# A change to a kernel

A Trainium2 kernel in raw Bass. Each change is traced through the code before it is run; then its result is given, and at the end why.

## The inputs

From the reference program:

~~~python
D_MODEL = 1024
BATCH = 1
SEQ = 256
DEPTH = 1
MEM_LEN = 256
GLA_HEADS = 4
GLA_DK = 64
GLA_DV = 128
GLA_RANK = 16
GLA_TAU = 16.0
GLA_CHUNK = 64
GLA_QK = GLA_HEADS * GLA_DK
GLA_V = GLA_HEADS * GLA_DV
FOX_HEADS = 4
FOX_HD = 128
FOX_W = FOX_HEADS * FOX_HD
FOX_BLOCK = 128
MEM_HEADS = 4
MEM_HD = 128
MEM_W = MEM_HEADS * MEM_HD
N_BRANCH = 3
BRANCH_W = 512
D_FF = -(-8 * D_MODEL // (3 * 256)) * 256
EPS = 1e-6
IN_SIZES = (GLA_QK, GLA_QK, GLA_V, GLA_V, GLA_RANK,
            FOX_W, FOX_W, FOX_W, FOX_HEADS,
            MEM_W,
            N_BRANCH * D_MODEL)
IN_WIDTH = sum(IN_SIZES)
IN_OFFSETS = tuple(int(o) for o in np.cumsum(IN_SIZES)[:-1])
DEPTH_2 = 2
N_MIXERS = 2
NORM_EPS = 1e-6
NEG = -1e30
D_FF_2 = 4 * D_MODEL
RET_HEADS = 4
RET_DK = D_MODEL // RET_HEADS
RET_DV = 2 * RET_DK
RET_CHUNK = 128
RET_THETA = 10000.0
RET_IN = 2 * RET_HEADS * RET_DK + 2 * RET_HEADS * RET_DV
MOBA_HEADS = 8
MOBA_DH = D_MODEL // MOBA_HEADS
MOBA_BLOCK = 256
def setup_inputs(seed=0):
    out = dict(first_inputs(seed))
    for name, value in second_inputs(seed + 1).items():
        if name != "x":
            out[name + "_2"] = value
    return out
def setup_inputs(seed=0):
    import zlib
    import numpy as np
    out = dict(_drawn_inputs(seed))
    spreads = {}
    factors = {'g_gla_out': 35.448,
     'b_fox_f': 26.056,
     'g_fox_q': 104.588,
     'g_fox_k': 107.333,
     'g_mem': 8.0,
     'g_mem_q': 8.0,
     'g_mem_k': 8.0,
     'ln_mlp_post_1_2': 21.488,
     'b_gla_a': 3.072,
     'g_ffn': 8.0,
     'ln_mix_post_0_2': 42.184,
     'ln_mlp_pre_0_2': 37.408,
     'ln_mlp_post_0_2': 40.816,
     'ln_mix_pre_1_2': 3.489,
     'ln_mix_post_1_2': 44.016,
     'ln_mix_pre_0_2': 4.31,
     'ln_mlp_pre_1_2': 8.0}
    for name, (base, spread) in spreads.items():
        noise = np.random.default_rng([zlib.crc32(name.encode()), seed]).standard_normal(out[name].shape)
        drawn = base * np.exp(spread * noise) if base else spread * noise
        out[name] = __import__('jax').numpy.asarray(drawn.astype(out[name].dtype))
    for name, factor in factors.items():
        out[name] = (out[name] * factor).astype(out[name].dtype)
    return out
~~~

## The kernel

This version passes the check below. Parts that the changes do not touch are left out, as marked.

~~~python
from contextlib import ExitStack
import numpy as np
import concourse.bass as bass
from concourse import mybir
F32 = mybir.dt.float32
F32R = mybir.dt.float32r
U32 = mybir.dt.uint32
EXP_AND_LN = 6
ALU = mybir.AluOpType
ACT = mybir.ActivationFunctionType
AX = mybir.AxisListType
P = 128
TOK = 256
D = 1024
DK = D // P
C = 512
# ... lines 17 to 22 left out
HD = 128
# ... lines 24 to 26 left out
BRANCHES = ["mem", "gla", "fox"]
# ... lines 28 to 30 left out
    def unit(name, widths):
        U[name] = len(U)
        G[name] = len(kts)
        kts.extend(widths)
# ... lines 35 to 69 left out
RET_QK = ["ret0", "ret2", "ret1", "ret3"]
# ... lines 71 to 88 left out
IN_COLS = {"gqk": 0, "gv": 512, "gg": 1024, "fq": 1552, "fk": 2064, "fv": 2576, "mq": 3092}
GATE_COL = {"gla": 3604, "fox": 3604 + D, "mem": 3604 + 2 * D}
BRANCH_ROW = {"gla": 0, "fox": 1, "mem": 2}
def plan_aux():
    plan, used = {}, [0] * 4
    def use(name, banks, first=0):
        for b, bank in enumerate(banks):
            used[bank] += 1
            plan[(name, first + b)] = (bank, used[bank])
    use("memT", [0, 1, 2, 3])
    use("xT", [0, 1, 2, 3])
    use("small", [0])
# ... lines 101 to 113 stand in the diff
    use("cs", [3, 0])
    use("o", [1, 2])
    use("msc", [0, 1, 2, 3])
    use("mpT", [0, 1, 2, 3])
    use("moT", [0, 1, 2, 3])
    use("fqT", [0, 1])
    use("fkT", [2, 3])
    use("gyT", [0, 1])
# ... lines 122 to 217 left out
def build(nc, wstream, x_in, mem_in, cpack, gpack, wsmall, w_a2, b_a, b_fox, b_gate, post, rett, mobat, dmask, out):
    ctx = ExitStack()
    with ctx:
# ... lines 221 to 229 left out
        xTh, xTl = xT[:, :, 0, :], xT[:, :, 1, :]
# ... lines 231 to 240 left out
        foxr = at("foxr", [8, P], R + 14)
        fox_line = nc.dram_tensor("fox_line", (8, P), F32, kind="Internal").ap()
        gla_e = at("gla_e", [P, 4, 2, 256], R + 16)
        MK = at("MK", [P, 2, C], R + 24)
        MQ = at("MQ", [P, 2, C], R + 28)
        GQK = at("GQK", [P, 2, C], R + 32)
# ... lines 247 to 252 left out
        GV = at("GV", [P, 2, C], R + 44)
# ... lines 254 to 262 left out
        mqT = at("mqT", [P, 4, TOK], R + 52)
        mkT = at("mkT", [P, 4, TOK], R + 56)
# ... lines 265 to 321 left out
        def K(name, a=0, b=None):
            o, w = CONST[name]
            return cst[:, o + a:o + (w if b is None else b)]
        def gcol(name, k=0):
            o, _ = GAIN_COLS[name]
            return gains[:, o + k:o + k + 1]
        def S(name, a=0, b=None):
            o, w = SCAL[name]
            return sc[:, o + a:o + (w if b is None else b)]
# ... lines 331 to 338 left out
        def sem(name):
            if name not in sems:
                sems[name] = ctx.enter_context(nc.semaphore(name))
            return sems[name]
# ... lines 343 to 363 left out
        SQUARED = {"p3": "x3", "p5": "x5"}
# ... lines 365 to 368 left out
        def wait_aux(eng, name, b=0):
            k, n = AUX[(name, b)]
            eng.wait_ge(aux_ready[k], n)
            return aux[k]
        def wait_read(eng, name, b=0):
            k, n = AUX[(name, b)]
            eng.wait_ge(aux_free[k], n)
        def free(ins, name, b=0):
            return ins.then_inc(aux_free[AUX[(name, b)][0]], 1)
# ... lines 378 to 404 left out
        def _(pool):
            def power(key, n):
                pool.wait_ge(sem("norm_var"), NORMS[key])
                nc.gpsimd.tensor_tensor(S(f"{key}_rstd", 0, n), S(f"{key}_var", 0, n),
                                        K("minus_half").broadcast_to([P, n]), ALU.pow).then_inc(sem("norm_rstd"), 1)
            def per_head(rows):
                return rows[:, :, :].rearrange("p t (h d) -> p (t h) d", d=HD)
            def times_head(rows, key):
                pool.wait_ge(sem("norm_rstd"), NORMS[key])
                v = per_head(rows)
                return nc.gpsimd.tensor_tensor(v, v, S(f"{key}_rstd").unsqueeze(2).broadcast_to([P, 8, HD]), ALU.mult)
            def head_norm(key, unit, rows, before):
                wait_drained(pool, unit, 1)
                if before:
                    pool.wait_ge(sem("norm_var"), NORMS[before])
                nc.gpsimd.tensor_tensor(sq[:, :, :], rows[:, :, :], rows[:, :, :], ALU.mult).then_inc(sem(f"{key}_sq"), 1)
                power(key, 8)
                times_head(rows, key).then_inc(sem(f"{key}_unit"), 1)
# ... lines 423 to 432 left out
            wait_drained(pool, "gqk", 1)
            wait_read(pool, "cum")
            wait_read(pool, "suf")
            for e in range(3):
                nc.gpsimd.tensor_tensor(gla_e[:, 1 + e, :, :], gla_e[:, 1 + e, :, :],
                                        GQK[:, :, 0:256] if e == 0 else GQK[:, :, 256:512],
                                        ALU.mult).then_inc(sem("gla_in"), 1)
            wait_read(pool, "foxT")
            pool.dma_start(fox_line, foxr[:, :]).then_inc(sem("fox_out"), 16)
# ... lines 442 to 447 left out
            nc.gpsimd.tensor_tensor(GG[:, :, :], GG[:, :, :], gexp[:, :, :], ALU.mult).then_inc(sem("gg_silu"), 1)
# ... lines 449 to 454 left out
            pool.wait_ge(sem("norm_var"), NORMS["mq"])
            nc.gpsimd.tensor_tensor(sq[:, :, :], go[:, :, :], go[:, :, :], ALU.mult).then_inc(sem("go_sq"), 1)
            power("go", 8)
            pool.wait_ge(sem("gg_silu"), 1)
            nc.gpsimd.tensor_tensor(GG[:, :, :], go[:, :, :], GG[:, :, :], ALU.mult).then_inc(sem("go_gated"), 1)
# ... lines 460 to 470 left out
            nc.gpsimd.tensor_tensor(sq[:, :, :], FK[:, :, :], FK[:, :, :], ALU.mult).then_inc(sem("fk_sq"), 1)
# ... lines 472 to 479 left out
            def swiglu(n, count):
                pool.wait_ge(sem("lsig_ready"), count + 2)
                gup = gu[:, n % 2, :, 0:256]
                nc.gpsimd.tensor_tensor(gup, gup, gu[:, n % 2, :, 256:512], ALU.mult).then_inc(sem("ff_prod"), 1)
                pool.wait_ge(sem("ff_prod"), count + 1)
                pool.wait_ge(sem("ff_rec"), count + 1)
                nc.gpsimd.tensor_tensor(gup, gup, fe[:, n % 2, :, :], ALU.mult).then_inc(sem("ff_h"), 1)
# ... lines 487 to 494 left out
            for h in range(4):
                wait_drained(pool, f"ret{8 + h}", 1)
                pool.wait_ge(sem("rg_rec"), h + 1)
                nc.gpsimd.tensor_tensor(RG[:, h, :, :], RG[:, h, :, :], rge[:, :, :], ALU.mult).then_inc(sem("rg_silu"), 1)
# ... lines 499 to 502 left out
            def after_mix(p, xk, nxt):
                for t in range(2):
                    pool.wait_ge(sem(f"{p}_var"), t + 1)
                    nc.gpsimd.tensor_tensor(S(f"{p}_rstd", t, t + 1), S(f"{p}_var", t, t + 1),
                                            K("minus_half"), ALU.pow).then_inc(sem(f"{p}_rstd"), 1)
# ... lines 508 to 519 left out
            def rope(k, unit, rows, key):
# ... lines 521 to 524 left out
                for m, (half, f) in enumerate(((0, cos), (1, sin), (1, cos), (0, sin))):
                    nc.gpsimd.tensor_tensor(btmp[:, m, :, :, :], halves[half], f, ALU.mult).then_inc(sem("rope_part"), 1)
                pool.wait_ge(sem("rope_part"), 4 * k + 4)
                nc.gpsimd.tensor_tensor(halves[0], btmp[:, 0, :, :, :], btmp[:, 1, :, :, :], ALU.subtract).then_inc(sem("rope_half"), 1)
                nc.gpsimd.tensor_tensor(halves[1], btmp[:, 2, :, :, :], btmp[:, 3, :, :, :], ALU.add).then_inc(sem(key), 1)
                pool.wait_ge(sem("rope_half"), k + 1)
                pool.wait_ge(sem(key), k // 2 + 1)
# ... lines 532 to 537 left out
        def _(pe):
# ... lines 539 to 564 left out
            def product(name, operand, before=None, leave=0, bank_free=None):
                th, tl = operand
                for g in range(G[name], GEND[name] - leave):
                    if before and g - G[name] in before:
                        before[g - G[name]]()
                    granule(g % RING, g + 1, th, tl, kts_of(name, g), U[name] % 2, g == G[name], g == GEND[name] - 1,
                            bank_free or bank_read(name))
# ... lines 572 to 590 left out
            def open_aux(name, b=0):
                k, n = AUX[(name, b)]
                if n > 1:
                    pe.wait_ge(aux_free[k], n - 1)
                return aux[k]
            def done(ins, name, b=0):
                ins.then_inc(aux_ready[AUX[(name, b)][0]], 1)
            def turn(name, b, blocks):
                o = open_aux(name, b)
                for at, src in blocks:
                    tr = nc.tensor.transpose(o[0:src.shape[1], at:at + P], src, ident)
                done(tr, name, b)
            def turn_rows(name, rows, b):
                turn(name, b, [(kk * TOK + t * P, rows[:, t, (2 * b + kk) * P:(2 * b + kk + 1) * P])
                               for kk in range(2) for t in range(2)])
# ... lines 606 to 617 left out
            def wait_operand(name, banks):
                for b in banks:
                    wait_read(pe, name, b)
# ... lines 621 to 634 left out
                                    mm = nc.tensor.matmul(bank("mk", t), a[:, 4 * g + j, t * P:(t + 1) * P], w[:, g, j, :],
                                                          start=(g == 0 and j == 0 and q == 0), stop=(g == 1 and j == 3 and q == 2))
# ... lines 637 to 642 left out
            for b in range(4):
# ... lines 644 to 646 left out
                turn_rows("memT", mrows, b)
            keep_warm(2)
            first_unit()
            def turn_x():
                wait_operand("memT", (2, 3))
                pe.wait_ge(sem("x_in"), 16)
                for b in range(4):
                    turn_rows("xT", x, b)
            def narrow():
# ... lines 656 to 658 left out
                o = open_aux("small")
                for k in range(DK):
                    nc.tensor.matmul(o[0:20, :], wsmh[:, k, :], xT[:, k, :, :], start=(k == 0), stop=False, skip_group_check=True)
                    mm = nc.tensor.matmul(o[0:20, 0:TOK], wsml[:, k, :], xTh[:, k, :], start=False, stop=(k == DK - 1),
                                          skip_group_check=True)
                done(mm, "small")
            product("mv", (memTh, memTl), before={0: turn_x, 1: narrow})
            wait_read(pe, "small")
            o = open_aux("rows20")
# ... lines 668 to 671 left out
            done(mm, "rows20")
            def turn_ga():
                pe.wait_ge(sem("ga_rows"), 2)
                turn("gaT", 0, [(t * P, S("ga", 17 * t, 17 * t + 17)) for t in range(2)])
            product("mq", (xTh, xTl), before={1: turn_ga})
            wait_read(pe, "gaT")
            pe.wait_ge(sem("small_in"), 64)
            o = open_aux("z")
# ... lines 680 to 695 stand in the diff
                for t in range(2):
                    mm = nc.tensor.matmul(o[:, t * 256:(t + 1) * 256], K(mat), gla_e[:, 0, t, :], start=True, stop=True)
                done(mm, name)
            o = open_aux("dec")
            for pr in range(2):
                for t in range(2):
# ... lines 702 to 714 stand in the diff
            product("gg", (xTh, xTl))
            wait_read(pe, "gqT")
            wait_read(pe, "gkT")
            of = [open_aux("attn", odd) for odd in range(2)]
            for t in range(2):
                for pr in range(2):
                    at0 = (2 * t + pr) * P
                    for odd in range(2):
# ... lines 723 to 725 left out
                        if t == 1 and pr == 1:
                            done(mm, "attn", odd)
            pe.wait_ge(sem("gla_in"), 3)
            wait_drained(pe, "gv", 1)
            for b, chunks in enumerate(((0, 2), (1,))):
                o = open_aux("cs", b)
                for c in chunks:
                    t, s0 = c // 2, 64 * (c % 2)
                    for h in range(4):
                        r, pr = 64 * (h % 2), h // 2
                        at0 = (c // 2) * 256 + pr * P
                        mm = nc.tensor.matmul(o[r:r + 64, at0:at0 + P], gla_e[s0:s0 + 64, 3, t, 64 * h:64 * h + 64],
                                              GV[s0:s0 + 64, t, h * P:(h + 1) * P], start=True, stop=True)
                done(mm, "cs", b)
            product("fq", (xTh, xTl))
            of = []
            for odd in range(2):
                wait_read(pe, "attn", odd)
                of.append(open_aux("o", odd))
                for t in range(2):
                    for pr in range(2):
                        h, at0 = 2 * pr + odd, (2 * t + pr) * P
                        nc.tensor.matmul(of[odd][:, at0:at0 + P], gattn[:, odd, 2 * t + pr, :], GV[:, t, h * P:(h + 1) * P],
                                         start=(t == 0 and pr == 0), stop=False, skip_group_check=True)
            wait_read(pe, "cs", 0)
            for c in (1, 2, 3):
                t, half = c // 2, c % 2
                i0 = t * P + 64 * half
                for pr in range(2):
                    at0 = (2 * t + pr) * P
                    for odd in range(2):
                        r = 64 * odd
                        mm = nc.tensor.matmul(of[odd][64 * half:64 * half + 64, at0:at0 + P], gqT[r:r + 64, pr, i0:i0 + 64],
                                              state[r:r + 64, c - 1, pr, :], start=False, stop=(half == 1),
                                              skip_group_check=True)
                        if c == 3 and pr == 1:
                            done(mm, "o", odd)
            product("fk", (xTh, xTl))
            def scores(name, h, qT, kT, h0=0, causal=False):
                o = open_aux(name, h + h0)
# ... lines 766 to 768 left out
                                          start=True, stop=True)
                done(mm, name, h + h0)
            def turn_probs(name, h, pr, key, causal=False):
                pe.wait_ge(sem(key), 2 * h + 2)
                turn(name, h, [(ks * TOK + t * P, pr[:, h % 4, t, ks * P:(ks + 1) * P])
                               for ks in range(2) for t in range(2) if not (causal and ks > t)])
            def attend(name, h, v, pT, causal=False):
                o = open_aux(name, h)
                for ks in range(2):
# ... lines 778 to 785 stand in the diff
            def turn_mem():
                for h in range(4):
                    turn_probs("mpT", h, prob, "m_prob")
            product("gate_mem0", (xTh, xTl), before={1: turn_mem})
            wait_drained(pe, "mv", 1)
            for h in range(4):
                wait_read(pe, "mpT", h)
                attend("moT", h, lambda ks: MV[:, ks, h * HD:(h + 1) * HD], mpT)
            pe.wait_ge(sem("fq_unit"), 1)
            for b in range(2):
                turn_rows("fqT", FQ, b)
            pe.wait_ge(sem("fk_unit"), 1)
            for b in range(2):
                turn_rows("fkT", FK, b)
            def turn_gla():
                pe.wait_ge(sem("go_unit"), 1)
                for b in range(2):
                    turn_rows("gyT", GG, b)
            product("gate_gla0", (xTh, xTl), before={1: turn_gla})
            wait_operand("fqT", range(2))
            wait_operand("fkT", range(2))
            for h in range(4):
                o = open_aux("fsc", h)
                nc.tensor.matmul(o[:, 0:P], fqT[:, h, 0:P], fkT[:, h, 0:P], start=True, stop=True)
                mm = nc.tensor.matmul(o[:, TOK:2 * TOK], fqT[:, h, P:TOK], fkT[:, h, :], start=True, stop=True)
                done(mm, "fsc", h)
            product("gate_fox0", (xTh, xTl))
# ... lines 813 to 815 left out
            product("branch_mem0", yT["mem"])
            wait_drained(pe, "fv", 1)
            for h in range(4):
                wait_read(pe, "fpT", h)
                attend("foT", h, lambda ks: FV[:, ks, h * HD:(h + 1) * HD], fpT, causal=True)
# ... lines 821 to 877 left out
            def qk_unit(k):
                name = RET_QK[k]
                for c in range(4):
# ... lines 881 to 887 left out
                    for kt in range(DK):
# ... lines 889 to 891 left out
                        nc.tensor.matmul(o[:, :], Wh[:, g % RING, kt % 4, w], xT[:, kt, :, :], start=(kt == 0), stop=False,
                                         skip_group_check=True)
# ... lines 894 to 960 left out
            def turn_moba(name, rows, key, j):
                pe.wait_ge(sem(key), j + 1)
# ... lines 963 to 998 left out
        def _(act):
# ... lines 1000 to 1010 left out
            def split(g, i=None):
# ... lines 1012 to 1018 left out
                nc.scalar.activation(split_view(Wh, g), weight_view(raw, g), ACT.Copy).then_inc(hi_ready, 1)
            def unit(name, read_out=None, *urgent):
                for g in range(G[name], GEND[name] - 1):
                    split(g + RING)
                if read_out:
                    read_out()
                for step in urgent:
                    step()
                split(GEND[name] - 1 + RING)
            def rows(name, dst, key):
                def go():
                    act.wait_ge(sem("norm_rstd"), NORMS[key])
                    for t in range(2):
                        wait_unit(act, name, t)
                        nc.scalar.activation(dst(t), bank(name, t), ACT.Copy,
                                             scale=S(f"{key}_rstd", t, t + 1)).then_inc(drained["act"], 1)
                return go
            def high(name, b, dst, kts, gain=None):
# ... lines 1037 to 1041 left out
                for j, kt in enumerate(kts):
                    nc.scalar.activation(dst[:, kt, :], o[:, j * TOK:(j + 1) * TOK], ACT.Copy,
                                         scale=gcol(gain, kt)).then_inc(sem(f"{name}_hi"), 1)
            def high_tile(name, t, dst, gain=None):
                for b in (2 * t, 2 * t + 1):
                    o = wait_aux(act, name, b)
                    k0 = 4 * (b - 2 * t)
                    if gain is None:
                        nc.scalar.activation(dst[:, k0:k0 + 4, t * P:(t + 1) * P], o[:, :].rearrange("p (k t) -> p k t", t=P),
                                             ACT.Copy).then_inc(sem(f"{name}_hi"), 1)
                        continue
                    for j in range(4):
                        nc.scalar.activation(dst[:, k0 + j, t * P:(t + 1) * P], o[:, j * P:(j + 1) * P], ACT.Copy,
                                             scale=gcol(gain, k0 + j)).then_inc(sem(f"{name}_hi"), 1)
# ... lines 1056 to 1067 left out
            def square(scratch, src, total, signal, count, scale=1.0):
                if squared:
                    act.wait_ge(*squared.pop())
                nc.scalar.activation(scratch, src, ACT.Square, scale=scale, accum_out=total).then_inc(signal, 1)
                squared.append((signal, count))
            def square_sums(key, rows_of, scratch):
                for t in range(2):
                    square(scratch, rows_of[:, t, :], S(f"{key}_ss", t, t + 1), sem(f"{key}_ss"), t + 1)
            nc.scalar.add_instruction(mybir.InstLoadActFuncSet(name=nc.get_next_instruction_name(), act_func_set_id=EXP_AND_LN,
                                                               engine=mybir.EngineType.Activation))
            def split_half(g, half):
# ... lines 1079 to 1083 left out
                nc.scalar.activation(Wh[:, g, ks, :], raw[:, g, ks, :], ACT.Copy)\
# ... lines 1085 to 1095 left out
            nc.scalar.activation(wsmh[:, :, :], wsm[:, :, :], ACT.Copy).then_inc(sem("wsm_hi"), 1)
            for b in range(4):
                high("xT", b, xTh, (2 * b, 2 * b + 1), "g_mix")
            split(3)
            square_sums("x0", x, junk[:, :])
            unit("mk", rows("mk", lambda t: MK[:, t, :], "mem"))
            def narrow_rows():
                o = wait_aux(act, "small")
                free(nc.scalar.activation(narT[:, :, :], o[0:20, :], ACT.Copy), "small")
            def forget_logs():
                wait_read(act, "rows20")
                link(nc.scalar.activation(S("ffa"), S("ffz"), ACT.Abs))
                link(nc.scalar.activation(S("ffa"), S("ffa"), ACT.Exp, scale=-1.0))
                nc.scalar.activation(S("ffl"), S("ffa"), ACT.Ln, bias=1.0).then_inc(sem("ffl"), 1)
            unit("mv", narrow_rows, rows("mv", lambda t: MV[:, t, :], "mem"))
            forget_logs()
            def ga_turned():
                o = wait_aux(act, "gaT")
                free(nc.scalar.activation(gaT[:, :], o[0:17, 0:TOK], ACT.Copy), "gaT")
            unit("mq", ga_turned, rows("mq", lambda t: MQ[:, t, :], "x0"))
            o = wait_aux(act, "z")
# ... lines 1117 to 1127 stand in the diff
            free(nc.scalar.activation(gla_e[:, 2, :, :], o[:, :], ACT.Exp, scale=-tau), "cum")
            o = wait_aux(act, "suf")
# ... lines 1130 to 1145 stand in the diff
                    wait_unit(act, "gg", t)
                    nc.scalar.activation(gexp[:, t, :], bank("gg", t), ACT.Abs, scale=S("x0_rstd", t, t + 1))
                    nc.scalar.activation(GG[:, t, :], bank("gg", t), ACT.Copy,
                                         scale=S("x0_rstd", t, t + 1)).then_inc(drained["act"], 1)
                wait_drained(act, "gg", 1)
# ... lines 1151 to 1156 stand in the diff
                by_parity = go[:, :, :].rearrange("p t (r q c) -> p t r q c", r=2, q=2)
                free(nc.scalar.activation(by_parity[:, :, :, t, :], o[:, :].rearrange("p (t r c) -> p t r c", t=2, r=2),
                                          ACT.Copy), "o", t)
            unit("fk", rows("fk", lambda t: FK[:, t, :], "x0"))
            def exps(k, name, h, pr, src, nm, total):
                act.wait_ge(sem(f"{k}_max"), h + 1)
                for t in range(2):
                    i = nc.scalar.activation(pr[:, h % 4, t, 0:src(t).shape[1]], src(t), ACT.Exp, bias=nm(t), accum_out=total(t))
                    if name == "msc" and t == 1:
                        free(i, name, h)
# ... lines 1167 to 1172 left out
            unit("fv", rows("fv", lambda t: FV[:, t, :], "x0"))
            def probs_T(name, h, dst, causal=False):
                o = wait_aux(act, name, h)
                if causal:
                    nc.scalar.activation(dst[:, h % 4, 0, :], o[:, 0:TOK], ACT.Copy)
                    i = nc.scalar.activation(dst[:, h % 4, 1, P:TOK], o[:, TOK + P:2 * TOK], ACT.Copy)
                else:
                    i = nc.scalar.activation(dst[:, h % 4, :, :], o[:, :], ACT.Copy)
                free(i, name, h)
            def gate_log(b, n, tiles=(0, 1)):
                def go():
                    k = 3 * n + BRANCHES.index(b)
                    for t in tiles:
# ... lines 1186 to 1188 left out
                        link(nc.scalar.activation(o, o, ACT.Exp, scale=-1.0))
# ... lines 1190 to 1197 left out
            def fq_turned():
                act.wait_ge(sem("q_gains"), 2)
# ... lines 1200 to 1225 left out
            for b in BRANCHES:
                last = BRANCHES.index(b) - 1
# ... lines 1228 to 1237 left out
            def ff(n, i=None):
# ... lines 1239 to 1243 left out
                for t in range(2):
# ... lines 1245 to 1249 left out
                    nc.scalar.activation(fe[:, n % 2, t, :], o[:, 0:256], ACT.Abs,
                                         scale=S("x1_rstd", t, t + 1)).then_inc(sem("ff_abs"), 1)
                    nc.scalar.activation(gu[:, n % 2, t, :], o[:, :], ACT.Copy,
                                         scale=S("x1_rstd", t, t + 1)).then_inc(drained["act"], 1)
                act.wait_ge(sem("ff_abs"), count * 2 + 2)
                nc.scalar.activation(fe[:, n % 2, :, :], fe[:, n % 2, :, :], ACT.Exp, scale=-1.0).then_inc(sem("ff_exp"), 1)
# ... lines 1256 to 1260 left out
            def ff_high(n, i=None):
                k, use = AUX[(f"ffT{n}", 0)]
                act.wait_ge(aux_ready[k], use if i is None else i + use)
                dst = ffTh[:, :, :].rearrange("p (n k) t -> p n k t", k=2)
# ... lines 1265 to 1285 left out
            def rv_high(h):
                def go():
                    act.wait_ge(sem("x2_inv"), 1)
                    for t in range(2):
                        wait_unit(act, RET_V[h], t)
                        nc.scalar.activation(RV[:, h, t, :], bank(RET_V[h], t), ACT.Copy,
                                             scale=S("x2_inv", t, t + 1)).then_inc(sem("rv_hi"), 1)
                return go
            def qk_low(k):
                for c in range(4):
# ... lines 1296 to 1301 left out
                    nc.scalar.activation(rlow[:, c, :], qk_bank(c)[:, TOK:2 * TOK], ACT.Copy).then_inc(sem("qk_low"), 1)
# ... lines 1303 to 1309 left out
            for h in range(4):
                wait_read(act, "rsc", h)
                nc.scalar.activation(rscT[:, h, :], rdm[:, h, :], ACT.Copy).then_inc(sem("rsc_hi"), 1)
            unit(RET_V[3], rv_high(3))
            def gate_rows(h):
                def go():
                    if h:
                        act.wait_ge(sem("rg_silu"), h)
                    for t in range(2):
# ... lines 1319 to 1321 left out
                        nc.scalar.activation(RG[:, h, t, :], o[:, :], ACT.Copy,
                                             scale=S("x2_rstd", t, t + 1)).then_inc(drained["act"], 1)
# ... lines 1324 to 1363 left out
            def down_squares(p, name, n, tiles=(0, 1)):
                for t in tiles:
                    scale = D ** -0.5
                    if p in SQUARED:
                        act.wait_ge(sem("norm_rstd"), NORMS[SQUARED[p]])
                        scale = S(f"{SQUARED[p]}_invs", t, t + 1)
                    wait_unit(act, name, t)
                    square(junk[:, 0:C], bank(name, t), S(f"{p}_ss", 2 * t + n, 2 * t + n + 1), sem(f"{p}_ss"), ss_count(p, n, t),
                           scale=scale)
# ... lines 1373 to 1417 left out
            def bq_turned(j):
                for b in range(2):
                    o = wait_aux(act, f"bqT{j}", b)
                    free(nc.scalar.activation(bqT[:, 4 * j + 2 * b:4 * j + 2 * b + 2, :], o[:, :], ACT.Copy,
                                              scale=float(HD) ** -0.5), f"bqT{j}", b)
# ... lines 1423 to 1461 left out
        def _(dve):
# ... lines 1463 to 1473 left out
            def unit(name, read_out=None, *urgent):
                for g in range(G[name], GEND[name] - 1):
                    split(g + RING)
                if read_out:
                    read_out()
                for step in urgent:
                    step()
                split(GEND[name] - 1 + RING)
# ... lines 1482 to 1524 left out
            def power_in(key, n, width, need):
                dve.wait_ge(sem(f"{key}_ss"), need)
                nc.vector.tensor_scalar(S(f"{key}_var", 0, n), S(f"{key}_ss", 0, n), 1.0 / width, EPS, ALU.mult, ALU.add)\
                    .then_inc(sem("norm_var"), 1)
            def head_sums(key):
                dve.wait_ge(sem(f"{key}_sq"), 1)
# ... lines 1531 to 1539 left out
            def turned(name, b, dst, scale=None):
                o = wait_aux(dve, name, b)
                if scale is None:
                    free(nc.vector.tensor_copy(dst, o[:, :]), name, b)
                else:
                    free(nc.vector.tensor_scalar(dst, o[:, :], scale, None, ALU.mult), name, b)
# ... lines 1546 to 1558 left out
                if b < 2:
                    split_half(0, b)
            split_half(1, 0)
            split_half(1, 1)
            split(2)
            power_in("mem", 2, D, 2)
            dve.wait_ge(sem("wsm_hi"), 1)
            nc.vector.tensor_tensor(wsml[:, :, :], wsm[:, :, :], f32(wsmh), ALU.subtract).then_inc(sem("wsm_lo"), 1)
# ... lines 1567 to 1573 stand in the diff
            head_sums("mk")
            def narrow():
                o = wait_aux(dve, "rows20")
                dve.wait_ge(sem("small_in"), 64)
                dve.wait_ge(sem("norm_rstd"), NORMS["x0"])
                dve.wait_ge(sem("ga_ones"), 1)
                for t in range(2):
                    nc.vector.tensor_scalar(S("ga", 17 * t, 17 * t + 16), o[:, 32 * t:32 * t + 16], S("x0_rstd", t, t + 1), None,
                                            ALU.mult).then_inc(sem("ga_rows"), 1)
                for t in range(2):
                    i = nc.vector.scalar_tensor_tensor(out=S("ffz", 4 * t, 4 * t + 4), in0=o[:, 32 * t + 16:32 * t + 20],
                                                       scalar=S("x0_rstd", t, t + 1), in1=S("b_fox"), op0=ALU.mult, op1=ALU.add)
                    if t == 1:
                        free(i, "rows20")
                dve.wait_ge(sem("ffl"), 1)
                nc.vector.scalar_tensor_tensor(out=S("lf"), in0=S("ffz"), scalar=0.0, in1=S("ffl"), op0=ALU.min,
                                               op1=ALU.subtract).then_inc(sem("lf"), 2)
            unit("mv")
            narrow()
            unit("mq")
            head_sums("mq")
            dve.wait_ge(sem("gla_l"), 1)
            o = wait_aux(dve, "z")
            free(nc.vector.scalar_tensor_tensor(out=gla_e[:, 0, :, :].rearrange("p t c -> p (t c)"), in0=o[:, :], scalar=0.0,
                                                in1=gla_e[:, 3, :, :].rearrange("p t c -> p (t c)"),
                                                op0=ALU.min, op1=ALU.subtract), "z")
            nc.vector.memset(gattn[:, :, :, :], 0.0).then_inc(sem("gattn_zero"), 1)
# ... lines 1601 to 1609 stand in the diff
            for t in range(2):
# ... lines 1611 to 1616 stand in the diff
            for c in (1, 2):
                o = wait_aux(dve, "cs", 2 - c)
                if c == 2:
                    dve.wait_ge(sem("gla_step"), 1)
                for pr in range(2):
                    at0 = (c // 2) * 256 + pr * P
                    i = nc.vector.scalar_tensor_tensor(out=state[:, c, pr, :], in0=state[:, c - 1, pr, :],
                                                       scalar=S("dec", 4 * pr + c, 4 * pr + c + 1), in1=o[:, at0:at0 + P],
                                                       op0=ALU.mult, op1=ALU.add)
                    if pr == 1:
                        free(i, "cs", 2 - c)
# ... lines 1628 to 1638 left out
            def normed(k, h, pr, rec, total, widths):
                link(nc.vector.reciprocal(rec(0, 2), total(0, 2)))
                for t in range(2):
                    v = pr[:, h % 4, t, 0:widths[t]]
                    nc.vector.tensor_scalar(v, v, rec(t, t + 1), None, ALU.mult).then_inc(sem(f"{k}_prob"), 1)
# ... lines 1644 to 1649 left out
            def gate_rows(b, n):
                def go():
                    k = 3 * n + BRANCHES.index(b)
                    dve.wait_ge(sem(f"bias{k % 2}"), 16 * (k // 2 + 1))
                    for t in range(2):
                        wait_unit(dve, f"gate_{b}{n}", t)
                        nc.vector.scalar_tensor_tensor(out=gate[b][:, t, :], in0=bank(f"gate_{b}{n}", t),
                                                       scalar=S("x0_rstd", t, t + 1), in1=grow[:, (k % 2) * C:(k % 2 + 1) * C],
                                                       op0=ALU.mult, op1=ALU.add).then_inc(sem("gate_z"), 1)
# ... lines 1659 to 1666 left out
            def branch_rows(b, n):
                def go(tiles=(0, 1)):
                    dve.wait_ge(sem("gate_rec"), 3 * n + BRANCHES.index(b) + 1)
                    for t in tiles:
                        wait_unit(dve, f"branch_{b}{n}", t)
                        m = merged[:, t, n * C:(n + 1) * C]
                        dst = m if b == "mem" else gate[b][:, t, :]
# ... lines 1674 to 1702 left out
                    nc.vector.scalar_tensor_tensor(out=prob[:, h, 0, 0:P], in0=o[:, 0:P], scalar=S("foxc", h, h + 1),
                                                   in1=fox_past[:, 0, h, :], op0=ALU.add, op1=ALU.add)
# ... lines 1705 to 1787 left out
            def turn_parts(k, odd):
                dve.wait_ge(sem("qk_read"), 4 * k + 2 * odd + 2)
                src = reo[:, 2 * odd:2 * odd + 2, :]
                cos, sin = (rtab[:, f, :].unsqueeze(1).broadcast_to([P, 2, TOK]) for f in (0, 1 + odd))
                nc.vector.tensor_tensor(rcos[:, 2 * odd:2 * odd + 2, :], src, cos, ALU.mult)
                nc.vector.tensor_tensor(rsin[:, 2 - 2 * odd:4 - 2 * odd, :], src, sin, ALU.mult).then_inc(sem("qk_part"), 1)
            def qk_rows(k):
                name, dst, j = RET_QK[k], (rqT, rkT)[k % 2], k // 2
# ... lines 1796 to 1820 left out
            nc.vector.tensor_scalar(S("x2_rs"), S("x2_rstd"), 256.0 ** -0.5, None, ALU.mult).then_inc(sem("x2_rs"), 1)
# ... lines 1822 to 1834 left out
            def ry_rows(h):
                dve.wait_ge(sem("rg_silu"), h + 1)
                for t in range(2):
                    nc.vector.scalar_tensor_tensor(out=RO[:, t, h, :], in0=RO[:, t, h, :],
                                                   scalar=S("ro_rstd", 2 * h + t, 2 * h + t + 1), in1=RG[:, h, t, :],
                                                   op0=ALU.mult, op1=ALU.mult).then_inc(sem("ry_rows"), 1)
# ... lines 1841 to 1851 left out
            nc.vector.tensor_scalar(S("ro_var"), S("ro_ss"), 1.0 / C, EPS, ALU.mult, ALU.add).then_inc(sem("norm_var"), 1)
# ... lines 1853 to 1864 left out
            def gained(p, name, n, k):
                def go(tiles=(0, 1)):
                    dve.wait_ge(sem("post_in"), 16 * k)
                    for t in tiles:
                        dve.wait_ge(sem(f"{p}_ss"), ss_count(p, n, t))
                        dst, gain = ygs(p)[:, t, n * C:(n + 1) * C], grow[:, n * C:(n + 1) * C]
# ... lines 1871 to 1884 left out
            def residual(p, name, xname, tiles=(0, 1)):
                for t in tiles:
                    wait_drained(dve, name, t)
                    dve.wait_ge(sem(f"{p}_rstd"), t + 1)
                    for n in range(2):
                        v = x[:, t, n * C:(n + 1) * C]
                        nc.vector.scalar_tensor_tensor(out=v, in0=ygs(p)[:, t, n * C:(n + 1) * C], scalar=S(f"{p}_rstd", t, t + 1),
                                                       in1=v, op0=ALU.mult, op1=ALU.add).then_inc(sem(f"{xname}_rows"), 1)
# ... lines 1893 to 1901 left out
            def mlp(m, xname, p, after, gain, post_k):
                x_stats(xname)
                def turn_pair(k, first, last):
# ... lines 1905 to 1908 left out
                    src = held[:, k, :, :, :].rearrange("p t n (k j) -> p t (n k) j", j=P)
                    dst = htmp[:, :, :].rearrange("p k (t j) -> p t k j", j=P)
# ... lines 1911 to 1921 left out
                def inverse():
                    dve.wait_ge(sem("norm_var"), NORMS[xname])
                    link(nc.vector.reciprocal(S(f"{xname}_inv"), S(f"{xname}_var")))
                    nc.vector.tensor_scalar(S(f"{xname}_invs"), S(f"{xname}_inv"), D ** -0.5, None,
                                            ALU.mult).then_inc(sem("norm_rstd"), 1)
# ... lines 1927 to 1979 left out
            def moba_probs(h):
# ... lines 1981 to 1986 left out
                for t in range(2):
                    v = pr[:, h % 4, t, :]
                    nc.vector.tensor_scalar(v, v, S("bs_b", 2 * h + t, 2 * h + t + 1), S("bs_rec", 2 * h + t, 2 * h + t + 1),
                                            ALU.add, ALU.mult).then_inc(sem("b_prob"), 1)
# ... lines 1991 to 2019 left out
def kernel(**inputs):
    import concourse.bacc as _bacc
    from concourse.bass_utils import run_bass_kernel_spmd as _run
    I = {k: np.asarray(v) for k, v in inputs.items()}
# ... lines 2024 to 2052 left out
    def cols(v):
# ... lines 2054 to 2072 left out
~~~

## The check

Each version is built for the chip and then run in the instruction-level simulator with its race detector on. The run must end, and the outputs must be finite and agree with the reference within bounds. A version can fail by a data race, a semaphore race, a deadlock, NaN or inf, wrong values, a read of memory that it has not written, or a refusal by the build. The simulator fills memory that was never written with NaN and refuses most reads of bytes that still belong to an earlier tile. The race detector takes semaphore waits and drains, with what follows from them, as order. Queue order serves between TensorE's matmuls and transposes, except in the row-tile case below; on another engine it does not order a compute instruction's write after an earlier compute instruction's read, whatever the distance. It also counts as data races, when nothing orders them, two engines on one PSUM bank and 32-partition quadrant, reads included; two matmuls from different row tiles of one tiling mode into one bank and quadrant; and two Pool instructions in which different Q7 cores both read or both write the same 16 partitions, the cores being counted from each operand's start partition. A wait on an engine's compute instruction covers its earlier compute instructions. Most reads of SBUF or PSUM bytes last written under another tensor's name are refused, padding included.

## Change 1, to the kernel above

~~~diff
--- before.py
+++ after.py
@@ -101,13 +101,11 @@
     use("rows20", [1])
     use("gaT", [1])
     use("z", [0])
-    use("mkT", [2, 3])
     use("foxcum", [1])
     use("cum", [2])
     use("suf", [3])
     use("dec", [0])
-    use("mqT", [1, 2])
-    use("foxT", [0])
+    use("foxT", [1])
     use("gqT", [3])
     use("gkT", [0])
     use("attn", [1, 2])
@@ -680,16 +678,12 @@
             for t in range(2):
                 mm = nc.tensor.matmul(o[:, t * 256:(t + 1) * 256], gaT[:, t * P:(t + 1) * P], wa2[:, :], start=True, stop=True)
             done(mm, "z")
-            def turn_mk_and_sums():
-                pe.wait_ge(sem("mk_unit"), 1)
-                for b in range(2):
-                    turn_rows("mkT", MK, b)
-                pe.wait_ge(sem("lf"), 2)
-                o = open_aux("foxcum")
-                nc.tensor.matmul(o[:, 0:8], K("upto"), S("lf"), start=True, stop=False, skip_group_check=True)
-                mm = nc.tensor.matmul(o[:, 4:8], K("ones"), S("lf", 0, 4), start=False, stop=True, skip_group_check=True)
-                done(mm, "foxcum")
-            product("gqk", (xTh, xTl), before={1: turn_mk_and_sums})
+            pe.wait_ge(sem("lf"), 2)
+            o = open_aux("foxcum")
+            nc.tensor.matmul(o[:, 0:8], K("upto"), S("lf"), start=True, stop=False, skip_group_check=True)
+            mm = nc.tensor.matmul(o[:, 4:8], K("ones"), S("lf", 0, 4), start=False, stop=True, skip_group_check=True)
+            done(mm, "foxcum")
+            product("gqk", (xTh, xTl))
             wait_read(pe, "z")
             for name, mat in (("cum", "chunk_upto"), ("suf", "chunk_after")):
                 o = open_aux(name)
@@ -702,13 +696,9 @@
                     mm = nc.tensor.matmul(o[:, 4 * pr + 2 * t:4 * pr + 2 * t + 2], gla_e[:, 0, t, pr * P:(pr + 1) * P],
                                           K("half"), start=True, stop=True)
             done(mm, "dec")
-            def turn_mq():
-                pe.wait_ge(sem("mq_unit"), 1)
-                for b in range(2):
-                    turn_rows("mqT", MQ, b)
-                wait_read(pe, "foxcum")
-                turn("foxT", 0, [(0, S("foxc"))])
-            product("gv", (xTh, xTl), before={1: turn_mq})
+            product("gv", (xTh, xTl))
+            wait_read(pe, "foxcum")
+            turn("foxT", 0, [(0, S("foxc"))])
             for name, e in (("gqT", 1), ("gkT", 2)):
                 pe.wait_ge(sem("gla_in"), e)
                 turn_rows(name, gla_e[:, e, :, :], 0)
@@ -778,8 +768,8 @@
                     q0 = P if causal and ks else 0
                     mm = nc.tensor.matmul(o[:, q0:TOK], v(ks), pT[:, h % 4, ks, q0:TOK], start=(ks == 0), stop=(ks == 1))
                 done(mm, name, h)
-            wait_operand("mkT", range(2))
-            wait_operand("mqT", range(2))
+            pe.wait_ge(sem("mk_turned"), 1)
+            pe.wait_ge(sem("mq_scaled"), 1)
             for h in range(4):
                 scores("msc", h, mqT, mkT)
             product("fv", (xTh, xTl))
@@ -1117,11 +1107,7 @@
             link(nc.scalar.activation(gla_e[:, 1, :, :], o[:, :], ACT.Abs))
             link(nc.scalar.activation(gla_e[:, 2, :, :], gla_e[:, 1, :, :], ACT.Exp, scale=-1.0))
             nc.scalar.activation(gla_e[:, 3, :, :], gla_e[:, 2, :, :], ACT.Ln, bias=1.0).then_inc(sem("gla_l"), 1)
-            def mk_turned():
-                for b in range(2):
-                    o = wait_aux(act, "mkT", b)
-                    free(nc.scalar.activation(mkT[:, 2 * b:2 * b + 2, :], o[:, :], ACT.Copy, scale=gcol("g_mk")), "mkT", b)
-            unit("gqk", mk_turned, rows("gqk", lambda t: GQK[:, t, :], "x0"))
+            unit("gqk", rows("gqk", lambda t: GQK[:, t, :], "x0"))
             tau = 1.0 / 16.0
             o = wait_aux(act, "cum")
             nc.scalar.activation(gla_e[:, 1, :, :], o[:, :], ACT.Exp, scale=tau)
@@ -1130,16 +1116,11 @@
             free(nc.scalar.activation(gla_e[:, 3, :, :], o[:, :], ACT.Exp, scale=tau), "suf")
             o = wait_aux(act, "dec")
             free(nc.scalar.activation(S("dec"), o[:, 0:8], ACT.Exp, scale=tau), "dec")
-            def mq_turned():
-                act.wait_ge(sem("q_gains"), 1)
-                for b in range(2):
-                    o = wait_aux(act, "mqT", b)
-                    free(nc.scalar.activation(mqT[:, 2 * b:2 * b + 2, :], o[:, :], ACT.Copy, scale=S("gmq_s")), "mqT", b)
-                o = wait_aux(act, "foxT")
-                free(nc.scalar.activation(foxr[:, :], o[0:8, 0:P], ACT.Copy, scale=-1.0), "foxT")
-            unit("gv", mq_turned, rows("gv", lambda t: GV[:, t, :], "x0"))
+            unit("gv", rows("gv", lambda t: GV[:, t, :], "x0"))
             o = wait_aux(act, "gqT")
             free(nc.scalar.activation(gqT[:, :, :], o[:, :], ACT.Copy, scale=64.0 ** -0.5), "gqT")
+            o = wait_aux(act, "foxT")
+            free(nc.scalar.activation(foxr[:, :], o[0:8, 0:P], ACT.Copy, scale=-1.0), "foxT")
             def gg_rows():
                 act.wait_ge(sem("norm_rstd"), NORMS["x0"])
                 for t in range(2):
@@ -1151,6 +1132,10 @@
                 log_part(gexp[:, :, :])
             unit("gg", gg_rows)
             sigmoid(gexp[:, :, :], 1, sem("gg_rec"))
+            act.wait_ge(sem("q_gains"), 1)
+            act.wait_ge(sem("mk_turned"), 1)
+            act.wait_ge(sem("mq_turned"), 1)
+            nc.scalar.activation(mqT[:, :, :], mqT[:, :, :], ACT.Copy, scale=S("gmq_s")).then_inc(sem("mq_scaled"), 1)
             unit("fq", rows("fq", lambda t: FQ[:, t, :], "x0"))
             for t in range(2):
                 o = wait_aux(act, "o", t)
@@ -1567,7 +1552,8 @@
             for b in range(4):
                 low("xT", b, xTl, xTh, (2 * b, 2 * b + 1), "g_mix")
             split(3)
-            nc.vector.tensor_scalar(S("gmq_s"), gcol("g_mq"), float(HD) ** -0.5, None, ALU.mult).then_inc(sem("q_gains"), 1)
+            nc.vector.scalar_tensor_tensor(out=S("gmq_s"), in0=gcol("g_mq"), scalar=float(HD) ** -0.5, in1=gcol("g_mk"),
+                                           op0=ALU.mult, op1=ALU.mult).then_inc(sem("q_gains"), 1)
             nc.vector.tensor_scalar(S("gfq_s"), gcol("g_fq"), float(HD) ** -0.5, None, ALU.mult).then_inc(sem("q_gains"), 1)
             x_stats("x0")
             unit("mk")
@@ -1601,9 +1587,20 @@
             def fox_sums():
                 o = wait_aux(dve, "foxcum")
                 free(nc.vector.tensor_copy(S("foxc"), o[:, 0:8]), "foxcum")
-            unit("gqk", fox_sums)
-            unit("gv")
+            def turn_heads(key, rows, dst, first, last):
+                dve.wait_ge(sem(f"{key}_unit"), 1)
+                src = rows[:, :, :].rearrange("p t (h d) -> p t h d", d=HD)
+                cols = dst[:, :, :].rearrange("p h (t j) -> p t h j", j=P)
+                for ab in range(first, last):
+                    a, b = 32 * (ab // 4), 32 * (ab % 4)
+                    i = nc.vector.transpose(cols[b:b + 32, :, :, a:a + 32], src[a:a + 32, :, :, b:b + 32])
+                if last == 16:
+                    i.then_inc(sem(f"{key}_turned"), 1)
+            unit("gqk", fox_sums, lambda: turn_heads("mk", MK, mkT, 0, 8))
+            turn_heads("mk", MK, mkT, 8, 16)
+            unit("gv", lambda: turn_heads("mq", MQ, mqT, 0, 8))
             turned("gkT", 0, gkT[:, :, :])
+            turn_heads("mq", MQ, mqT, 8, 16)
             unit("gg", lambda: log_sigmoid(gexp[:, :, :], GG[:, :, :], 1))
             dve.wait_ge(sem("gattn_zero"), 1)
             mask = K("chunk_upto").bitcast(U32).unsqueeze(1).broadcast_to([P, 4, P])
@@ -1611,6 +1608,7 @@
                 o = wait_aux(dve, "attn", t)
                 free(nc.vector.copy_predicated(gattn[:, t, :, :], mask, o[:, :].rearrange("p (h i) -> p h i", h=4)), "attn", t)
             wait_read(dve, "dec")
+            dve.wait_ge(sem("mq_turned"), 1)
             o = wait_aux(dve, "cs", 0)
             nc.vector.tensor_copy(state[:, 0, :, :], o[:, 0:256]).then_inc(sem("gla_state"), 1)
             dve.wait_ge(sem("gla_state"), 1)
~~~

### Trace

1. The hunks in diff order.
 - `plan_aux`: drops "mkT" [2,3] and "mqT" [1,2], and moves "foxT" from bank 0 to bank 1.
 - PE: `turn_mk_and_sums` goes; foxcum matmuls move before `product("gqk")`. `turn_mq` goes; foxT is turned after `product("gv")`.
 - PE before `scores("msc")`: waits on `mk_turned` and `mq_scaled` replace aux waits.
 - ACT: `mk_turned()` and `mq_turned()` evacuations go; the foxr copy moves after the gqT copy; an in-place scale of `mqT` by `gmq_s` is added.
 - DVE: `gmq_s` becomes g_mq * HD^-0.5 * g_mk; 32x32 block transposes write mkT and mqT; a `mq_turned` wait is added before `state`.

2. Aux counts per bank, after msc's predecessors.
 Bank 0: memT 1, xT 2, small 3, z 4, dec 5, gkT 6, then cs b=1 7. Bank 1: memT, xT, rows20 3, gaT 4, foxcum 5, foxT 6, attn0 7, o0 8. Bank 2: memT, xT, cum 3, attn1 4, o1 5. Bank 3: memT, xT, suf 3, gqT 4, cs0 5.
 PE must open in this order on each bank. Bank 0: z, dec, gkT, cs1. Bank 1: gaT, foxcum, foxT, attn0. Bank 3: suf, gqT, cs0. The code order matches. `free` must occur once per use: foxcum by DVE `fox_sums`, foxT by ACT.
 gqT and gkT are opened after foxT, and the banks are distinct. Counts agree.

3. Does foxcum's earlier place block? PE waits `lf` >= 2 before gqk. `lf` is incremented in DVE `narrow()`, after unit("mv") and before unit("mq"). It needs `ffl` from ACT `forget_logs`, after ACT unit("mv"). Neither needs PE's gqk product. PE has already run the mq product, whose granules need splits up to DVE's unit("mq"), which comes after `lf`. No cycle.
 open_aux("foxcum") waits aux_free[1] >= 4, meaning gaT freed; ACT's `ga_turned` in unit("mq") does that, and PE already waited for it.

4. Does ACT order block anything? ACT: z, unit("gqk", rows), cum, suf, dec, unit("gv"), gqT, foxT, gg.
 PE: gv product, wait foxcum, foxT, gqT, gkT, gg product. foxcum is freed by DVE in unit("gqk", fox_sums,...). gqT on PE waits `gla_in` >= 1 from Pool, which waits gqk drained and cum and suf read by ACT. Fine.
 Pool order: `wait_read(pool,"foxT")` follows the gla_in products, so gla_in reaches 3 without foxT. PE reaches foxT without gla_in. No loop.

5. DVE order: in unit("gqk", fox_sums, turn_heads mk 0..8), splits to the penultimate come first, then foxcum, then the `mk_unit` wait, then the last split.
 `mk_unit` comes from Pool `head_norm("mk")`, which needs mk drained, norm_var and its own `power`; the line calling it is left out. Previously PE waited for mk_unit inside gqk, so it was produced by then. DVE's head_sums("mk") precedes. Does Pool's route to mk_unit depend on later DVE work? `head_norm(key, unit, rows, before)` may wait norm_var of `before`; any such value was needed under the old gqk wait also.
 `mq_unit`: DVE waits inside unit("gv"). Pool order between mq's head_norm and the gla_in products: lines 423 to 432 sit before the gla_in products. `wait_drained(pool,"gqk",1)` comes after, so mk and mq norms presumably precede. The old PE wait on mq_unit was inside gv with gla_in later, consistent with this.
 If mq norm is before gla_in, its inputs are head_sums("mq") (DVE, before z) and mq drained. Both are satisfied before DVE's unit("gqk").

6. What of the ring? A split by ACT or DVE needs granules freed by PE. DVE `turn_heads("mk",8,16)` comes after gqk's last split; PE does not need DVE until gv's splits. Delay only.
 On PE the z bank's read: wait_read("z") after gqk needs DVE z and ACT. DVE reads z before unit("gqk"). Its `gla_l` comes from ACT before unit("gqk"). Good.

7. Are the block transposes legal and right? src = rows as [p, t, h, d]; `src[a:a+32, :, :, b:b+32]` has dims [32, 2, 4, 32], strides 512, 128, 1. The destination `cols[b:b+32, :, :, a:a+32]` is [32, t, h, j] with dst [P,4,256] viewed as p t h j, strides 128, 256, 1. The free sizes are 2*4*32 = 256 on both, eight blocks of 32x32.
 The Trainium skill's Vector page says that path gives independently transposed 32x32 blocks. For block (t,h): out[b+d', t, h, a+j'] = src[a+j', t, h, b+d'], which is mqT[d, h, t*128+j] = MQ[t*128+j, h*128+d]. That matches what PE transposing wrote: dst[:, 2b+kk, t*P+...].
 ab over 0..15: ab=0 gives a=0,b=0; ab=7 gives a=32,b=96; ab=15 gives a=96,b=96. All 16 are covered. Input and output may start in different partition quadrants; is that a hang? is_A needs two SBUF inputs; transpose has one. Held only delays. A 4-D pattern of partition plus three free dims is within the 4-D tensor layout. `mlp.turn_pair` already rearranges four-dim views for what appears a similar operation, though its call is left out.

8. Is the dtype consistent? The 32x32 transposer handles fp32 elsewhere only if the hidden lines do so. MK, mkT are given by `at` with no printed dtype; PE consumed mqT and mkT before after an ACT write. If mqT and mkT were F32R, an ACT write rounds them, and a DVE transpose would move raw fp32 bits. mqT is rewritten by ACT Copy, mkT is not. Printed `at("mqT", [P, 4, TOK], R + 52)` has the same form as `gla_e` and `MK`, which PE transposes with ident and Pool multiplies; `f32(wsmh)` shows that F32R tensors are marked otherwise. So these are fp32 by the printed form.

9. Whose bytes are mkT and mqT? mqT is at R+52, mkT at R+56, each 4*256*4 = 4 KiB, so R+52..R+60. The first write moved: mkT was written by ACT during gqk, after mk_unit; now by DVE at the same phase. mqT was written by ACT in gv; now DVE in gv.
 Does an earlier tensor occupy R+52..60 with readers ordered only against ACT? Lines 254 to 262 hide neighbours. Early tenants could be x's or memory's operands (memTh, memTl), read by PE in mk, mv. DVE's wait on mk_unit covers PE's mk product through drain; a memT tenant would still be read by PE in mv. DVE has passed `z`, which PE issued after mv and mq, and foxcum via aux_ready; a wait on PE's instruction covers its earlier ones. So PE readers are closed. ACT readers are covered by `gla_l`. Pool readers up to mk_unit.

10. mqT in place: ACT waits q_gains >= 1, mk_turned, mq_turned, then reads and writes mqT element for element. Its scale is gmq_s, the first q_gains increment. DVE's next toucher: none printed until the scores. PE waits mq_scaled, and mk_turned >= 1. i.then_inc on the last transpose covers the earlier ones on DVE. Is q_gains a semaphore race? Two increments, both DVE, in queue order; threshold 1 was already used, so 1 can only be the first.

11. Do DVE transposes and Pool writes on MK or MQ race? DVE waits the unit semaphore, inclusive of Pool's last product. Later writers of MK, MQ bytes under another name (R+24..R+32; gla_e at R+16 spans 8 KiB to R+24) were ordered after PE's reads by way of aux_ready or aux_free; now they must be ordered after DVE's transposes. The printed `dve.wait_ge(sem("mq_turned"), 1)` before `gla_state` gives that order to DVE's write of `state`: `state` may lie on MK or MQ bytes. DVE itself writing `state` needs a drain or wait, since DVE queue order does not order a compute instruction's write after an earlier compute instruction's read; the added wait closes this.
 `gattn` memset precedes unit("gqk"), before the transposes, so MK/MQ cannot hold it in the passing code. ACT writes after: gqT and GV, FQ; ACT's GV is R+44. FQ is written after ACT waited mq_turned. gqT is written by ACT before ACT's mq_turned wait; GG and gexp likewise, and gkT is written by DVE between the mq halves. Were gqT on MK's or MQ's bytes, the old code would have had PE's turn reads closed by aux_ready, and now nothing. Their addresses are in the omitted lines, so whether they overlap cannot be shown.

12. Algebra: scores are sum over d of q_d k_d g_mq g_mk HD^-0.5. The gain sits per partition d on mqT, as both gains are [P,1] per head dim. Folding leaves the dot product unchanged. g_mq and g_mk are factored by 8 each, no overflow. mkT has no other printed user. `gmq_s` in0 and in1 start at partition 0.
 The DVE write of gmq_s needs gains loaded, as before, for both columns of the same `gains` buffer.

13. PE's removed waits: wait_operand("mkT"/"mqT") also implied ACT progress. msc opens banks 0..3 with aux_free counts: bank 1 msc needs o0 freed, and so on, independently. foxT on bank 1 frees before attn0 opens; attn0 waits aux_free[1] >= 6, freed by ACT after gqT, and ACT is not blocked on attn. ACT's wait for mq_turned precedes unit("fq"), while DVE reaches mq_turned after gkT, which PE issues before gg. No cycle: the splits in DVE's unit("gg") come after mq halves 8..16, which need mq_unit and stand behind gkT.

14. Forecast: every printed count, semaphore and layout closes. The riskiest new access is the DVE transpose read of MK and MQ against later tenants of their bytes; `dve.wait_ge(sem("mq_turned"), 1)` and ACT's wait on the same semaphore close the printed cases. What remains is an unseen overlap with gqT, GG, gkT or gexp. A pass is the likelier result.

Verdict before the run: it passes the check (chance of passing: 75 in 100).

### Result

The version passed the check. It also gave the right result on a Trainium2 chip.

## Why change 1 passed

A near version failed with a data race:

~~~text
RaceCondition: Single-core race (core 0)
WRITE(state_74) without proper synchronization with prior op READ(MQ_70) which is DVE instruction #77, but this WRITE is only synchronized with DVE instructions through #76.
Prior Instruction I-7463 : DVE StreamTranspose wait:S[mq_unit]>=1 out=[dt.float32@mqT_89_set+64:[[1024, 32], [128, 2], [256, 4], [1, 32]]] in=[dt.float32@MQ_70_set+65536:[[1024, 32], [128, 8], [1, 32]]] 
Current Instruction I-7484 : DVE TensorCopy wait:S[aux_ready3]>=5 out=[dt.float32@state_74_set:[[768, 128], [1, 256]]] in=[dt.float32@aux3_set:[[512, 128], [1, 256]]]  update:S[gla_state]++1
~~~

From that version to this one:

~~~diff
--- before.py
+++ after.py
@@ -1609,4 +1609,5 @@
                 free(nc.vector.copy_predicated(gattn[:, t, :, :], mask, o[:, :].rearrange("p (h i) -> p h i", h=4)), "attn", t)
             wait_read(dve, "dec")
+            dve.wait_ge(sem("mq_turned"), 1)
             o = wait_aux(dve, "cs", 0)
             nc.vector.tensor_copy(state[:, 0, :, :], o[:, 0:256]).then_inc(sem("gla_state"), 1)
~~~

The change moves the reads of `MQ` from TensorE to DVE, and that is where it could break most easily. The near version's message names the pair: `READ(MQ_70)` by a DVE StreamTranspose and `WRITE(state_74)` by a DVE TensorCopy, so `state` takes over bytes of `MQ`.

I-7463 waits on `S[mq_unit]>=1` and reads from offset 65536, which is partition 64 at 1024 elements a partition. It is therefore the ab = 8 block, the first of `turn_heads("mq", MQ, mqT, 8, 16)`. The TensorCopy waits on `aux_ready3>=5`, the `cs` product, which does not depend on those transposes; the message says DVE was synchronized only through #76, one short of #77.

The deciding rule is the check's: queue order on an engine other than TensorE does not order a compute instruction's write after an earlier compute instruction's read. `dve.wait_ge(sem("mq_turned"), 1)` closes it. The last transpose increments that semaphore, and a wait on an engine's compute instruction covers its earlier compute instructions. ACT's own `mq_turned` wait, which the near version has too, does not order this write.

In the kernel before the change TensorE read `MQ` in `turn_mq`, ahead of the `cs` matmuls on the same queue, so `aux_ready3>=6` covered those reads.

The trace in hindsight. Step 11 decided it: it asked whether `state` may lie on `MK` or `MQ` bytes and closed the case with the wait that the near version lacks. One clause of step 3 is wrong: `unit` calls `split(g + RING)`, and the prologue already splits granules up to 3, so the `mq` granules are split before `unit("mq")` and the `mq` product does not show that `lf` has come. Its conclusion holds, since no wait printed in `narrow()` depends on the `gqk` product. The bank counts in step 2 recount correctly, among them bank 3 with `cs` at 5.

Step 5 rested on left-out lines for where Pool runs the head norms, step 9 for earlier tenants of `mqT`, and step 11 for the addresses of `gqT`, `GG`, `gkT` and `gexp`; step 8 inferred fp32 from the form of `at`. The message shows `MQ` and `mqT` as float32 and bears out the strides in step 7. The pass settles for the simulator that no such overlap races, and the chip run that the result is right there.

To carry over. When a read of a buffer moves from TensorE to DVE, check every later DVE write to a tensor that reuses those bytes for a wait that covers the last moved read, since the check does not take DVE queue order as ordering a compute instruction's write after an earlier compute instruction's read.
